# Transformer block: gated linear and dilated attention, squared-ReLU feed-forward

A Trainium2 kernel in Tile, and a series of changes to it. Each change is traced through the code, then its result is given.

The kernel projects the normed input, runs a gated linear attention stream beside dilated attention branches, mixes both through `w_out`, and applies a two-layer feed-forward with a squared ReLU. Most of the large products use a seven-product Strassen scheme, the second feed-forward layer uses the longer list `PRODUCTS`, and `mm3` multiplies operands that `split` has divided into a high and a low part. Nearly all of SBUF is one pool of 25 slots under tag `u`; PSUM is eight banks under four tags; intermediate results pass through DRAM tiles. PE multiplies, ScalarE and VectorE split and accumulate, and DMAs on the SP, GpSimd and ScalarE queues move data. The framework sets the semaphores from the order in which the code accesses each tile, and gives a slot back after a tile's last access.

## The inputs

The reference program's inputs, by name, type and shape:

~~~text
x: float32 [1, 2048, 1024]
attn_norm_g: float32 [1, 1024]
w_in: float32 [1, 1024, 3088]
gla_gate_w2: float32 [1, 16, 256]
gla_gate_b: float32 [1, 256]
gla_norm_g: float32 [1, 512]
rel_bias: float32 [32, 8]
w_out: float32 [1, 1024, 1024]
mlp_norm_g: float32 [1, 1024]
w_ff1: float32 [1, 1024, 4096]
w_ff2: float32 [1, 4096, 1024]
final_norm_g: float32 [1024]
~~~

## The kernel

This version passes the check below. Parts that the changes do not touch are left out, as marked.

~~~python
import math
from contextlib import ExitStack
import numpy as np
import concourse.bass as bass
import concourse.tile as tile
from concourse import mybir
from concourse.masks import make_identity
F32 = mybir.dt.float32
FR = mybir.dt.float32r
I32 = mybir.dt.int32
AF = mybir.ActivationFunctionType
OP = mybir.AluOpType
AX = mybir.AxisListType
S = 2048
D = 1024
NT = S // 128
HT = NT // 2
CH = D // 128
FF = 4096
EPS = 1e-6
BIG = 3e38
NEG = 1e30
GQ, GK, GV, GR, DQ, DK, DV = 0, 256, 512, 1024, 1552, 2064, 2576
DIL = (1, 4, 16)
SLOT = 2112
AHEAD, LAG = 3, 2
OTHER = [7, 9, 10, 11, 12, 13] + [14 * k + n for k in (1, 2, 3) for n in (0, 8, 10, 11, 12, 13)]
G0, GE = 8, 56
BANKS = {"a": 2, "c": 3, "d": 2, "o": 1}
SUMS = """14 = a00 + a02
# ... lines 31 to 57 left out
SUMS = [line.split() for line in SUMS.splitlines()]
EARLY, LATE = 5, 12
SINGLE = {0: "a10", 1: "a13", 2: "a32", 22: "a01"}
PRODUCTS = """1 . =00 +01 | +11
# ... lines 62 to 86 left out
def _product(line):
    left, right = line.split("|")
    sign, chained, *parts = left.split()
    read = lambda w: (w[0], int(w[1]), int(w[2]))
    return float(sign), chained == "c", [read(w) for w in parts], [read(w) for w in right.split()]
PRODUCTS = [_product(line) for line in PRODUCTS.splitlines()]
NPH = len(PRODUCTS)
RESIDUAL = {(0, 1): 5, (3, 0): 6, (0, 0): 7, (1, 0): 8, (3, 1): 9, (2, 1): 10, (1, 1): 11, (2, 0): 14}
MADE = [int(w[0]) for w in SUMS if w[0][0] != "t"]
AT = {p: i for i, p in enumerate(MADE + list(SINGLE))}
def emit(tc, a, stop=99):
    nc = tc.nc
    V, A, G, T, SP = nc.vector, nc.scalar, nc.gpsimd, nc.tensor, nc.sync
    es = ExitStack()
    const = es.enter_context(tc.tile_pool(name="const", bufs=1))
    up = es.enter_context(tc.tile_pool(name="up", bufs=1))
    psum = es.enter_context(tc.tile_pool(name="psum", bufs=1, space=bass.MemoryType.PSUM))
    dram = es.enter_context(tc.tile_pool(name="dram", bufs=1, space=bass.MemoryType.DRAM))
    def ps(tag):
        return psum.tile([128, 512], F32, name="ps_" + tag, tag=tag, bufs=BANKS[tag])
    def slot(name, dt=F32, n=SLOT):
        return up.tile([128, SLOT], dt, name=name, tag="u", bufs=25)[:, :n]
    def view(t, shape):
        n = int(np.prod(shape))
        names = "abcd"[:len(shape)]
        return t[:, :n].rearrange(f"p ({' '.join(names)}) -> p {' '.join(names)}", **dict(zip(names, shape)))
    def bcast_row(ap, n):
        return bass.AP(tensor=ap.tensor, offset=ap.offset, ap=[[0, 128], [1, n]])
    def mm3(out, sh, sl, mh, ml, first, last, **kw):
        T.matmul(out, sh, mh, start=first, stop=False, **kw)
        T.matmul(out, sl, mh, start=False, stop=False, **kw)
        T.matmul(out, sh, ml, start=False, stop=last, **kw)
    def token_rows(ap, c, row, width=D):
        return bass.AP(tensor=ap.tensor, offset=ap.offset + c * 128 * row,
                       ap=[[row, 16], [16 * row, 8], [1, width]])
    A.preload_act_table_set("natural_log_exp_and_others")
    ident = const.tile([128, 128], F32, name="ident")
    make_identity(nc, ident)
    perm = const.tile([128, 128], F32, name="perm")
# ... lines 126 to 128 left out
    pair = const.tile([128, 2], F32, name="pair")
# ... lines 130 to 132 left out
    stats = const.tile([128, 48], F32, name="stats")
# ... lines 134 to 141 left out
    def rstd_of(ssq, width, n=1, bias=eps):
        r = stat(n)
        A.activation(r, ssq, AF.Ln, bias=bias, scale=1.0 / width)
        A.activation(r, r, AF.Exp, scale=-0.5)
        return r
    def normed(src, dst, g):
        ss = stat()
        A.activation(dst, src, AF.Square, accum_out=ss)
        r = rstd_of(ss, D)
        V.scalar_tensor_tensor(dst, src, r, g, op0=OP.mult, op1=OP.mult)
    def split_transposed(src, dst, tags="cd"):
        for q in range(2):
            pv = view(ps(tags[q]), (4, 128))
# ... lines 155 to 159 left out
    def T_slots(name, n):
        return [[[view(slot(f"{name}{b}{q}{i}", FR), (4, 512)) for i in range(2)] for q in range(2)] for b in range(n)]
    def T_of(m, t):
        return lambda q: [m[t // 4][q][i][:, :, t % 4 * 128:t % 4 * 128 + 128] for i in range(2)]
    def T_at(m, c, b, cols=slice(0, 512)):
        return [m[b][c // 4][i][:, c % 4, cols] for i in range(2)]
    def log_sigmoid(e, p):
        A.activation(e, p, AF.Abs)
        A.activation(e, e, AF.Exp, scale=-1.0)
        A.activation(e, e, AF.Ln, bias=1.0)
        V.scalar_tensor_tensor(e, p, 0.0, e, op0=OP.min, op1=OP.subtract)
    gqD = dram.tile([2, 128, S], F32, name="gqD")
    gkD = dram.tile([2, 128, S], F32, name="gkD")
    gvD = dram.tile([S, 512], F32, name="gvD")
    srD = dram.tile([S, 512], F32, name="srD")
    glD = dram.tile([S, 256], F32, name="glD")
    qD = [dram.tile([128, 2, S], F32, name=f"qD{p}") for p in range(4)]
    kD = [dram.tile([128, 2, S], F32, name=f"kD{p}") for p in range(4)]
    vD = dram.tile([S, 512], F32, name="vD")
    vN = dram.tile([S, 512], F32, name="vN")
    boD = [[dram.tile([S, 132], F32, name=f"boD{p}_{b}") for b in range(2)] for p in range(4)]
    mixD = dram.tile([S, D], F32, name="mixD")
    hD = dram.tile([S, D], F32, name="hD")
    hTD = dram.tile([2, 7, 128, 4, 512], F32, name="hTD")
    actD = dram.tile([NPH, 128, 8, 2, 256], F32, name="actD")
    rowD = dram.tile([8, 3, 384], F32, name="rowD")
    rbD = [dram.tile([8, 128, 384], F32, name=f"rbD{d}") for d in range(3)]
# ... lines 187 to 191 left out
    small = const.tile([128, 96], F32, name="small")
    lows = [misc[:, 2 * D:2 * D + 50], small[:, :50].bitcast(FR)]
    GP = 1056
# ... lines 195 to 198 left out
    def stage():
        stg_at[0] = (stg_at[0] + 1) % 4
        return stg_ring[:, stg_at[0]]
    groups = [("dv", DV, 256), ("gr", GR, 264), ("dq", DQ, 128), ("dk", DK, 128), ("dq", DQ + 256, 128),
              ("dk", DK + 256, 128), ("gq", GQ, 128), ("gk", GK, 128), ("gv", GV, 256)]
    NG = len(groups)
# ... lines 205 to 215 left out
    TF = {j: [slot(f"tb{j}", FR) for _ in range(2 if j < 7 else 1)] for j in order}
    xt = slot("xt")
    TF[7].append(slot("wcomb", FR))
    TB = {j: [view(t, (4, 512)) for t in TF[j]] for j in order}
    xs = [t[:, D * q:D * q + D] for t in (xp, bp) for q in range(2)] + [c22[:, :D], last[:, :D]]
    xs += [xt[:, D * q:D * q + D] for q in range(2)]
    gD, wD = dram.tile([1, D], F32, name="gD"), dram.tile([17, 256], F32, name="wD")
    nTD = dram.tile([7, 128, 4, 512], F32, name="nTD")
    def raw_of(g, n):
        w = groups[g % NG][2]
        if w > 128:
            return raws[n][:, :, :, :w]
        return view(raw_slots[n][:, GP * (g % NG % 2):], (2, 4, 128))
    def load_w(g, n, k):
        if g < 2 * NG:
            _, c0, w = groups[g % NG]
            (SP if g < 2 or chained(g) else G).dma_start(raw_of(g, n)[:, k], w_in[:, 4 * k:4 * k + 4, c0 + n * w:c0 + n * w + w])
    def comb(at, w):
        t = view(combs[at % 3], (2, 4, max(w, 256)))
        return [t[:, q, :, :w] for q in range(2)]
# ... lines 236 to 268 left out
    FREE = {}
# ... lines 270 to 296 left out
    def outputs(g):
        if g == 0:
            return c11, c12, c21, CX
        return (c11, c22, c21, c12) if swapped[g] else (c11, c12, c21, c22)
# ... lines 301 to 339 left out
    def bank():
        banks[0] += 1
        return ps("acao"[banks[0] % 4])
    first_w = [[combs[1], TF[7][1]], [combs[0], combs[2]]]
    def prep_block(n, k):
        w = view(first_w[n][k], (2, 4, 256))
        split(w[:, 0], w[:, 1], raws[n][:, k, :, :256])
    def block(n, k, t):
# ... lines 348 to 351 left out
        B = TB[((1, 2), (4, 3))[t // 4][k]]
        W = view(first_w[n][k], (2, 4, 256))
# ... lines 354 to 361 left out
    def product(at, i):
# ... lines 363 to 370 left out
        B, W = TB[j], comb(at, w)
# ... lines 372 to 393 left out
            def done(*which, q=None):
                for t in range(i - e, i + 1):
                    for n, k in which:
                        finish(g, n, k, t, q)
# ... lines 398 to 435 left out
    def bias_rows():
        rb, oh, rbo = xp[:33, :8], view(xp[:33, 8:], (3, 384)), view(bp[:8], (3, 384))
        SP.dma_start(rb[:32], a["rel_bias"])
        SP.dma_start(oh, a["c_onehot"])
        V.memset(rb[32:33], NEG)
        yield
        V.tensor_scalar(rb[:32], rb[:32], -1.0, None, op0=OP.mult)
        for d in range(3):
            p = ps("d")
            T.matmul(p[:8, :384], rb, oh[:, d], start=True, stop=True)
            V.tensor_copy(rbo[:, d], p[:8, :384])
        SP.dma_start(rowD, rbo)
        yield
    def spread_bias(d, h):
        row = rowD[h:, d]
        tc.keep_in_program_order(
            SP.dma_start(rbD[d][h:h + 2].rearrange("h p n -> p h n"),
                         bass.AP(tensor=row.tensor, offset=row.offset, ap=[[0, 128], [3 * 384, 2], [1, 384]])))
    def split(hi, lo, src):
        A.activation(hi, src, AF.Copy)
        V.tensor_tensor(lo, src, hi.bitcast(F32), op=OP.subtract)
    def x_load(t, dst):
        SP.dma_start(dst, x2[t * 128:t * 128 + 128])
    X = {}
# ... lines 460 to 465 left out
    def x_scale(t, cs=slice(0, D)):
        V.scalar_tensor_tensor(xs[t][:, cs], xs[t][:, cs], X[t], CX[:, cs], op0=OP.mult, op1=OP.mult)
# ... lines 468 to 478 left out
    def parts(j, i):
        return [v[:, :, i * 128:i * 128 + 128] for v in TB[j]]
    def kept(t, pv):
        for q in range(2):
            A.activation(view(xs[t][:, 512 * q:], (4, 128)), pv[q], AF.Copy)
# ... lines 484 to 494 left out
    def sum_parts(i):
        for q in range(2):
            split(*parts(5 + q, i), view(xs[i + 4][:, 512 * q:], (4, 128)))
    def sixth_sum(i):
        b21, t2 = [view(xs[k][:, 512:], (4, 128)) for k in (i, i + 4)]
        V.tensor_tensor(b21, b21, t2, op=OP.subtract)
    def last_sums(i):
        b11, t2 = view(xs[i], (4, 128)), view(xs[i + 4][:, 512:], (4, 128))
        V.tensor_tensor(b11, t2, b11, op=OP.subtract)
    def second_half():
        b = [view(bp[:, 512 * q:], (4, 128)) for q in range(4)]
        for i in range(4):
            for k in range(2):
                x_load(8 + 4 * k + i, xp[:, D * k:D * k + D])
            yield
            for k in range(2):
                xt = xp[:, D * k:D * k + D]
                ss = stat()
                tc.keep_in_program_order(A.activation(bp[:, :D], xt, AF.Square, accum_out=ss))
                r = rstd_of(ss, D)
                V.scalar_tensor_tensor(xt, xt, r, gB, op0=OP.mult, op1=OP.mult)
            yield
            for k in range(2):
                for q, pv in enumerate(transposed(xp[:, D * k:], pin=True, by=perm)):
                    A.activation(b[2 * k + q], pv, AF.Copy)
                yield
            (b11, b21, b12, b22), (t2, t4, t3) = b, [view(xp[:, 512 * q:], (4, 128)) for q in range(3)]
            V.tensor_tensor(b12, b12, b11, op=OP.subtract)
            V.tensor_tensor(t2, b22, b12, op=OP.subtract)
            for j, v in ((2, b21), (1, b11), (5, b12), (6, t2), (3, b22), (4, t4), (7, t3)):
                if j == 5:
                    yield
                    V.tensor_tensor(t4, b21, t2, op=OP.subtract)
                    V.tensor_tensor(t3, t2, b11, op=OP.subtract)
                SP.dma_start(nTD[j - 1][:, :, i * 128:i * 128 + 128], v)
            yield
    pairs, outs = {}, {}
    def pin(ins, h):
        if h == 0:
            tc.keep_in_program_order(ins)
    def load_head(h):
        pr, hh = divmod(h, 2)
        t = pairs[h] = [slot("qs", FR, S)]
        pin(SP.dma_start(t[0].bitcast(F32), qD[pr][64 * hh:64 * hh + 64].rearrange("r d s -> (r d) s")), h)
        yield
        for part in range(2):
            t.append(slot(f"k{part + 1}", FR, S))
            rows = kD[pr][64 * hh:64 * hh + 64, part]
            pin(SP.dma_start(t[-1].bitcast(F32), bass.AP(tensor=rows.tensor, offset=rows.offset,
                                                         ap=[[2 * S, 64], [0, 2], [1, S]])), h)
            yield
# ... lines 546 to 556 left out
    with tc.manual_schedule(engines={nc.tensor.engine, nc.vector.engine, nc.scalar.engine, nc.gpsimd.engine}):
# ... lines 558 to 581 left out
        def turned(t):
            return transposed(xs[t], by=perm)
        def both(n, t):
            for k in range(2):
                block(n, k, t)
# ... lines 587 to 661 left out
        for i in range(2):
            split(*parts(4, i), view(xs[i][:, 512:], (4, 128)))
            split(*parts(7, i), view(xs[i], (4, 128)))
        taken(1, 4)
        both(1, 6)
        split(*parts(4, 2), view(xs[2][:, 512:], (4, 128)))
        split(*parts(7, 2), view(xs[2], (4, 128)))
        both(1, 7)
        taken(1, 6)
        split(*parts(4, 3), view(xs[3][:, 512:], (4, 128)))
        split(*parts(7, 3), view(xs[3], (4, 128)))
        both(1, 2)
        both(1, 3)
        prep(8)
        taken(1, 2)
    for l in lows:
        A.activation(l[:, 16:50:33], pair, AF.Copy, scale=0.0, bias=1.0)
    for q in range(2):
        A.activation(w2b[:, 128 * q:128 * q + 128], ident, AF.Copy, scale=0.0)
    A.activation(w2b[:50], w2raw.bitcast(F32), AF.Copy)
    V.tensor_tensor(w2raw, w2raw.bitcast(F32), w2b[:50].bitcast(F32), op=OP.subtract)
    SP.dma_start(w2b[33:50].bitcast(F32), w2raw[33:].bitcast(F32))
    for gT in gTs:
        A.activation(gT, ident, AF.Copy, scale=0.0)
    other, back, bias = second_half(), [], bias_rows()
    for at in range(7, len(jobs)):
        g = jobs[at][0]
        prep(at + 2)
        if at in (7 * NG - 7, 7 * NG - 6):
            back.extend(reload(2 * (at - 7 * NG + 7) + k) for k in range(2))
        for i in range(4 if groups[g % NG][2] > 128 else 1):
            ready = gated[:]
            product(at, i)()
            for t in ready:
                gate_product(t)
                gated.remove(t)
        if behind and chained(g):
            f, *args = behind.pop(0)
            f(*args)
        if back and at >= 7 * NG - 5:
            back.pop(0)()
            back.pop(0)()
        if at in OTHER:
            next(other)
        if at == len(jobs) - 14:
            heads = load_head(0)
        if at in (len(jobs) - 13, len(jobs) - 10, len(jobs) - 9):
            next(heads)
        if at in (7 * NG + 3, 7 * NG + 5):
            next(bias)
        if 7 * NG + 8 <= at < 7 * NG + 44 and at % 3 == 0:
            spread_bias(2 - (at - 7 * NG - 8) // 12, (at - 7 * NG - 8) // 3 % 4 * 2)
    if stop <= 1:
        es.close()
        return
    def load_v(pr, br, later=lambda n, f, *args: f(*args)):
        vt = view(slot("v"), (NT, 130))
        G.memset(vt[:, :, 0:130:129], 1.0)
        v = vt[:, :, 1:129]
        src = vD[:, pr * 128:pr * 128 + 128]
        if br == 0:
            SP.dma_start(v, src.rearrange("(t p) n -> p t n", p=128))
        elif br == 1:
            w = src.rearrange("(b x r i) n -> b x i r n", b=4, r=4, i=8)
# ... lines 726 to 731 left out
    def load_bias(d):
# ... lines 733 to 735 left out
        if d == 2:
            nb.append(view(t[:, 1024:], (4, 256)))
        for h in range(8):
            base = rbD[d][h]
            dst = nb[2][:, h] if d == 2 else nb[3][:, h % 4]
            SP.dma_start(dst, bass.AP(tensor=base.tensor, offset=base.offset + 127 + (256 - n),
                                      ap=[[383, 128], [1, n]]))
            if d == 0:
                G.tensor_copy(nb[0][:, h].rearrange("p (w r i) -> p w r i", w=2, r=16),
                              dst.rearrange("p (w i r) -> p w r i", w=2, r=16))
            elif d == 1:
                G.tensor_copy(nb[1][:, h].rearrange("p (w j i) -> p w j i", w=8, j=4),
                              dst.rearrange("p (w i j) -> p w j i", w=8, j=4))
    packed = {}
    def pack_q(h, br, part):
        if part == 0:
            packed[h, br] = slot("qp", FR, S)
        src, dst = pairs[h][0], packed[h, br]
        if br == 1:
            dst = dst[:, 512 * part:512 * part + 512].rearrange("e (r i) -> e i r", r=4)
            src = src[:, 512 * part:512 * part + 512].rearrange("e (i r) -> e i r", r=4)
        else:
            dst = dst.rearrange("e (r i) -> e r i", r=16)[:, 4 * part:4 * part + 4]
            src = src.rearrange("e (i r) -> e r i", r=16)[:, 4 * part:4 * part + 4]
        G.tensor_copy(dst, src)
    def windows(br, n):
        step = (1, 4, 1)[br]
        if br == 2:
            return n, [0]
        return (n, [0]) if n < step else (n - step, [0, 1])
# ... lines 766 to 774 left out
    def work(name):
        i = ring.get(name, 0)
        ring[name] = (i + 1) % 4
        return ring[name + "s"][:, i]
    class Unit:
        def __init__(self, b, ns):
            self.b, self.ns = b, ns
            self.blocks = []
        def scores(self):
# ... lines 784 to 786 left out
            O = self.b.O
# ... lines 788 to 847 left out
    def combine_load(pr, half):
        ts, u = slice(8 * half, 8 * half + 8), slot("cmb")
        R = [view(u[:, 1056 * b:], (8, 132)) for b in range(2)]
# ... lines 851 to 853 left out
    def combine(pr, t0, n, loaded, X):
        ts = slice(t0, t0 + n)
        R = [outs[pr, 0][:, ts], *[r[:, t0 % 8:t0 % 8 + n] for r in loaded]]
        at = (small if t0 < 8 else gst["small"])[:, t0 // 4 % 2 * 48 if n == 4 else 0:]
        E, Z, M = view(at, (3, n, 2)), view(at[:, 6 * n:], (2, n, 2)), view(at[:, 10 * n:], (n, 2))
        nm = [r[:, :, 130:132] for r in R]
        den = [r[:, :, 0:130:129] for r in R]
        W = X if pr == 3 else G
# ... lines 862 to 891 left out
    def issue_later(n, *args):
        due.append((clock[0] + n, args))
# ... lines 894 to 954 left out
    def gla_steps():
        gla_decay(0)
        yield
        gla_load(1)
        gla_scores(0)
        yield
        for t in range(NT):
            more = t + 1 < NT
            sg, sr = gst["sg"], gst["sr"][t % 2]
            A.activation(sg, sr, AF.Abs)
            A.activation(sg, sg, AF.Exp, scale=-1.0)
            if more:
                gla_decay(t + 1)
                yield
            st, at, eq, em = gst["SS"], gst["AT"], gst["eq"][t % 2], gst["em"][t % 2]
            gv, sr, o, ss = gst["gv"][t % 2], gst["sr"][t % 2], gst["o"][t % 2], gst["ss"][t % 2]
            po = view(ps("o"), (2, 256))
            for j in range(2):
                for s in range(2):
                    h, oh = 2 * j + s, po[:, j, s * 128:s * 128 + 128]
                    T.matmul(oh, eq[:, j, s], st[:, j], start=True, stop=False)
                    T.matmul(oh, at[:, h], gv[:, h * 128:h * 128 + 128], start=False, stop=True)
            A.activation(o.rearrange("p (j s) e -> p j (s e)", s=2), po, AF.Copy)
            for h in range(4):
                A.activation(gst["sq"], o[:, h], AF.Square, accum_out=ss[:, h:h + 1])
            A.activation(sg, sg, AF.Ln, bias=1.0)
            V.scalar_tensor_tensor(sg, sr, 0.0, sg, op0=OP.min, op1=OP.subtract)
            yield
            if more:
                kn = gst["kn"]
                pk = view(ps("o"), (2, 128))
                for j in range(2):
                    T.transpose(pk[:, j], em[:, j], ident)
                A.activation(kn, pk, AF.Copy)
                gla_load(t + 2)
                gla_load_v(t + 1)
                yield
                gla_scores(t + 1)
            lr = stat(4)
            A.activation(lr, ss, AF.Ln, bias=eps, scale=1.0 / 128)
            A.activation(lr, lr, AF.Copy, scale=-0.5)
            G.tensor_tensor(o, o, view(sr, (4, 128)), op=OP.mult)
            for h in range(4):
                A.activation(sg[:, h * 128:h * 128 + 128], sg[:, h * 128:h * 128 + 128], AF.Exp, bias=lr[:, h:h + 1])
            yield
            V.tensor_tensor(o, o, view(sg, (4, 128)), op=OP.mult)
            issue_later(4, token_rows(mixD, t, D, width=512), o.rearrange("p h e -> p (h e)"))
            if more:
                pi, w = view(ps("o"), (2, 256)), gst["w"][1 - t % 2]
                for j in range(2):
                    T.matmul(pi[:, j], kn[:, j], gv[:, j * 256:j * 256 + 256], start=True, stop=True)
                for s in range(2):
                    r = slice(64 * s, 64 * s + 64)
                    V.tensor_tensor(st[r], st[r], pi[r, :, s * 128:s * 128 + 128], op=OP.add)
                for j in range(2):
                    A.activation(st[:, j], st[:, j], AF.Copy, scale=w[:, j:j + 1])
                yield
    wo = a["w_out"].rearrange("o (c p) n -> p (o c) n", p=128)
    WO, WB, loaded = {}, {}, []
    def block_view(j, c):
        if (j, c // 2) not in WB:
            WB[j, c // 2] = view(slot(f"wb{j}", FR), (2, 2, 512))
        return [WB[j, c // 2][:, c % 2, i] for i in range(2)]
    def wo_part(j, c):
        if j in (2, 3):
            return [WO[c][:, i, 512 * (j - 2):512 * (j - 2) + 512] for i in range(2)]
        return block_view(j, c)
    def load_wo(n):
        for _ in range(n):
            c = (4, 0, 1, 5, 2, 3, 6, 7)[len(loaded)]
            loaded.append(c)
            raw = slot("woraw")[:, :D]
            SP.dma_start(raw, wo[:, c])
            if c < 4:
                for j, n in ((1, 0), (12, 1)):
                    hi, lo = block_view(j, c)
                    r = raw[:, 512 * n:512 * n + 512]
                    A.activation(hi, r, AF.Copy, scale=gn[:, c:c + 1])
                    V.scalar_tensor_tensor(lo, r, gn[:, c:c + 1], hi.bitcast(F32), op0=OP.mult, op1=OP.subtract)
            else:
                w = WO[c - 4] = view(slot("wo", FR), (2, D))
                split(w[:, 0], w[:, 1], raw)
    wtD = dram.tile([4, 128, 2 * D], F32, name="wtD")
    def sum_wo(c):
        raw = slot("wtsum")
        for k in range(2):
            SP.dma_start(raw[:, D * k:D * k + D], wo[:, c + 4 * k])
        yield
        A.activation(raw[:, :D], raw[:, :D], AF.Copy, scale=gn[:, c:c + 1])
        b11, b12, b21, b22 = [raw[:, 512 * k:512 * k + 512] for k in range(4)]
        for dst, x, y in ((b12, b12, b11), (b22, b22, b12), (b21, b21, b22), (b11, b22, b11)):
            G.tensor_tensor(dst, x, y, op=OP.subtract)
            yield
        issue_later(4, wtD[c], raw[:, :2 * D])
        yield
    def mix_wo(c):
        raw = slot("wtraw")
        for k in range(2):
            SP.dma_start(raw[:, D * k:D * k + D], wtD[c, :, D * k:D * k + D])
        for k, j in ((1, 5), (3, 6), (2, 4), (0, 7)):
            split(*block_view(j, c), raw[:, 512 * k:512 * k + 512])
    list(heads)
    for part in range(4):
        pack_q(0, 2, part)
    ring["pes"], ring["pts"] = view(slot("pe"), (4, 512)), view(slot("pt"), (4, 512))
# ... lines 1060 to 1065 left out
    def alternate(*streams):
        streams = list(streams)
        while streams:
            for x in list(streams):
                if next(x, streams) is streams:
                    streams.remove(x)
    def before(b):
        pr, hh = divmod(b.h, 2)
        if (pr, b.br) not in outs:
            outs[pr, b.br] = view(slot(f"O{b.br}"), (NT, 132))
        b.head, b.O = pairs[b.h], outs[pr, b.br]
    def after(b):
        pr, hh = divmod(b.h, 2)
        if hh and b.br:
            store_branch(pr, b.br, b.O)
        if hh and pr < 3:
            vs[pr + 1, b.br] = load_v(pr + 1, b.br, lambda n, *f: at_unit(clock[0] + AHEAD + 1 + 2 * n, *f))
    units = []
    plan = {}
    def at_unit(n, *f):
        plan.setdefault(n, []).append(f)
    got, running = {}, {}
    def combine_at(pr, t0, n, at, steps):
        if at is not None:
            at_unit(at + AHEAD, lambda: got.update({(pr, t0 // 8): combine_load(pr, t0 // 8)}))
        def step():
            if (pr, t0) not in running:
                running[pr, t0] = combine(pr, t0, n, got[pr, t0 // 8], V if pr == 3 and t0 % 8 else G)
            next(running[pr, t0], None)
        for k in steps:
            at_unit(k + AHEAD, step)
    for pr in range(4):
        seq = [(hh, br) for hh in range(2) for br in (2, 1, 0)]
        if pr == 3:
            seq = [(0, 2), (0, 1), (1, 2), (1, 1), (0, 0), (1, 0)]
        for hh, br in seq:
            b = Branch()
            b.h, b.br = 2 * pr + hh, br
            m = 4 if br == 2 else 2
            first = len(units)
            if br:
                for part in range(4) if first else ():
                    at_unit(first - 4 + part, pack_q, b.h, br, part)
            if br == 2 and first:
                pieces = load_head(b.h)
                for n in (13, 11, 8):
                    at_unit(first - n, lambda p: next(p), pieces)
                if hh == 0:
                    for half in range(2):
                        combine_at(pr - 1, 8 * half, 8, first - 2 + 7 * half, [first + 4 + 7 * half + n for n in range(8)])
            if (pr, br) != (3, 0):
                for n in range(0, NT, m):
                    units.append(Unit(b, range(n, n + m)))
            elif hh:
                for n in range(0, NT, 4):
                    for w in (was, b):
                        units.extend(Unit(w, range(n + k, n + k + 2)) for k in (0, 2))
                for n, at in ((0, 8), (4, 15), (8, 14), (12, 18)):
                    combine_at(3, n, 4, first + 5 + n // 8 if n % 8 == 0 else None, [first + at + k for k in range(4)])
            was = b
    NU = len(units)
    sums_wo = [x for c in range(4) for x in [sum_wo(c)] * 6]
    for n, x in enumerate(sums_wo):
        at_unit(8 + AHEAD + n, next, x)
    for i in range(8):
        at_unit(NU - 28 + 3 * i + AHEAD, load_wo, 1)
    gla = gla_steps()
    for k in range(-AHEAD, NU + LAG):
        tr, pv, sc = iter(()), iter(()), iter(())
        if 0 <= k < NU:
            tr = units[k].transpose()
        if 0 <= k - LAG:
            u = units[k - LAG]
            u.b.v = vs[u.b.h // 2, u.b.br]
            pv = u.values()
        if k + AHEAD < NU:
            u = units[k + AHEAD]
            if u.ns[0] == 0:
                before(u.b)
            sc = u.scores()
        issue(k)
        for f, *args in plan.get(k + AHEAD, ()):
            f(*args)
        alternate(pv, sc, tr)
        if k >= G0 and (k - G0) * GE // 100 > (k - G0 - 1) * GE // 100:
            next(gla, None)
        if 0 <= k - LAG:
            u = units[k - LAG]
            if u.ns[-1] == NT - 1:
                after(u.b)
            elif u.ns[-1] == HT - 1 and u.b.h % 2 and u.b.br == 1:
                store_branch(u.b.h // 2, 1, u.b.O, 0)
    for _ in gla:
        pass
    for k in range(NU + LAG + AHEAD, max(plan) + 1):
        for f, *args in plan.get(k, ()):
            f(*args)
    issue(NU + 99)
    if stop <= 2:
        es.close()
# ... lines 1166 to 1168 left out
    hb4 = [view(bb[:, 512 * q:], (4, 128)) for q in range(4)]
    rb, TF, TB = [], {}, {}
    norms = []
    def store_T(t, *which):
        half, i = t // HT, t % 4
        for j, q in which:
            SP.dma_start(hTD[half, j - 1][:, :, i * 128:i * 128 + 128], hb4[q] if isinstance(q, int) else q)
# ... lines 1176 to 1196 left out
    def token_pieces(half, first, pace):
# ... lines 1198 to 1201 left out
        def load(n):
            if n < 14:
                SP.dma_start(piece(n), hTD[half, order[n // 2] - 1][:, 2 * (n % 2):2 * (n % 2) + 2].rearrange("p c s -> p (c s)"))
        def step(at):
            if at == first - 4:
                while len(rb) < 2:
                    rb.append(slot("rb"))
                for n in range(4):
                    load(n)
            for n in parts_at.get(at, ()):
                j = order[n // 2]
                if j not in TF:
                    TF[j] = [slot(f"hb{j}", FR) for _ in range(2)]
                    TB[j] = [view(v, (4, 512)) for v in TF[j]]
                cs = slice(1024 * (n % 2), 1024 * (n % 2) + 1024)
                split(*[v[:, cs] for v in TF[j]], piece(n))
                load(n + 4)
        return step
    tiles = [8 * half + i + 4 * k for half in range(2) for i in range(4) for k in range(2)]
    mxs, xhs = {}, {}
    def load_mix(p):
        if p < 8:
            u = mxs[p] = view(slot("mx"), (2, D))
            for e in range(2):
                t = tiles[2 * p + e]
                to = D - 128 if t < 8 else D
                for cs in (slice(0, 512), slice(512, to)) if p == 0 else (slice(0, to),):
                    SP.dma_start(u[:, e, cs], mixD[t * 128:t * 128 + 128, cs])
    def load_x(p, pin=False):
        if p < 8:
            u = xhs[p] = view(slot("xh"), (2, D))
            for e in range(2):
                t = tiles[2 * p + e]
                ins = SP.dma_start(u[:, e], x2[t * 128:t * 128 + 128])
                if pin:
                    tc.keep_in_program_order(ins)
    def mix_block(p, e, q, tag):
        t = tiles[2 * p + e]
        pv = view(ps(tag), (4, 128))
        for k in range(4):
            of = mxs[p][:, e, (4 * q + k) * 128:(4 * q + k + 1) * 128]
            T.transpose(pv[:, k], outs[3, 0][:, t, 1:129] if t < 8 and 4 * q + k == 7 else of, ident)
        return pv
    w1 = a["w_ff1"].rearrange("o (c p) n -> p (o c) n", p=128)
    NP = FF // 256
    order = (1, 2, 6, 5, 7, 3, 4)
    apart = [(g, j) for g in range(2) for j in order]
    mixed = [(0, 1), (0, 2), (0, 6), (1, 1), (0, 5), (1, 2), (0, 7), (1, 6), (0, 3), (1, 5), (0, 4), (1, 7), (1, 3), (1, 4)]
    jobs1 = [(g + n, j) for g in range(0, 2 * NP, 2) for n, j in (mixed if g in (0, NP - 2, NP) else apart)]
    raw1, combs1, acc1 = [], [], []
    def load_w1(g, halves=(0, 1)):
        if g < 2 * NP:
            if len(raw1) < 2:
                raw1.append(view(slot("w1raw"), (CH, 256)))
            g0 = g % NP * 256
            for k in halves:
                G.dma_start(raw1[g % 2][:, 4 * k:4 * k + 4], w1[:, 4 * k:4 * k + 4, g0:g0 + 256])
    def prep1(at):
        if at >= len(jobs1):
            return
        g, j = jobs1[at]
        if not combs1:
            combs1.extend(view(c[:, 1024 * q:], (2, 4, 128)) for c in [slot("w1comb", FR) for _ in range(2)]
                          for q in range(2))
        r = raw1[g % 2]
        (a11, a12), (a21, a22) = [[r[:, 4 * k:4 * k + 4, n * 128:n * 128 + 128] for k in range(2)] for n in range(2)]
        c = combs1[at % 4]
        split(c[:, 0], c[:, 1], {1: a11, 2: a12, 6: a11, 5: a21, 7: a11, 3: a12, 4: a22}[j])
        if j == 2:
            V.tensor_tensor(a21, a21, a22, op=OP.add)
            V.tensor_tensor(a11, a21, a11, op=OP.subtract)
            V.tensor_tensor(a12, a12, a11, op=OP.subtract)
        if j == 6:
            V.tensor_tensor(a11, a22, a11, op=OP.subtract)
        if j in (7, 4):
            load_w1(g + 2, (0,) if j == 7 else (1,))
    tags = list("acdcadco")
    def bank():
        tags.append(tags.pop(0))
        return ps(tags[-1])
    xs1, ring1, even, odd, sums1, banks = [], [], [], [], [], {}
    def act_block(name, cs):
        i, k = int(name[1]), int(name[2])
        t, lo = divmod(i, 2)
        return cs[k % 2][:, 2 * (k // 2) + t, 256 * lo:256 * lo + 256]
    def act_sums(half, q, cs, which):
        if not ring1:
            ring1.extend([view(slot("ring1"), (8, 256)), view(xs1[0][:, 1024:], (4, 256))])
        outs_, temps = ring1
        for name, _, x, op, y in which:
            at = MADE.index(int(name)) if name[0] != "t" else None
            value = lambda v: (act_block(v, cs) if v[0] == "a" else temps[:, int(v[1])] if v[0] == "t"
                               else outs_[:, MADE.index(int(v)) % 8])
            dst = temps[:, int(name[1])] if at is None else outs_[:, at % 8]
            V.tensor_tensor(dst, value(x), value(y), op=OP.add if op == "+" else OP.subtract)
            if at is not None and at % 2:
                SP.dma_start(actD[at - 1:at + 1, :, q, half].rearrange("r p s -> p r s"), outs_[:, at % 8 - 1:at % 8 + 1])
            yield
    def product1(at):
        g, j = jobs1[at]
        half, gh = divmod(g, NP)
        q, par = divmod(gh, 2)
        if not xs1:
            xs1.append(slot("xs1"))
        cs = even if par == 0 else odd
        if len(cs) < (2, 1)[par]:
            cs.append(view(slot("acc1"), (4, 512)))
        C4 = cs[q % len(cs)]
        X = xs1[0][:, 512 * par:512 * par + 512]
        c11, c12, c21, c22 = [C4[:, n] for n in range(4)]
        both = (even[q % len(even)], C4)
        if j in (1, 2, 5):
            banks[par, j] = bank()
        p = banks[par, {6: 1, 7: 1, 4: 1, 3: 5}.get(j, j)]
        B, W = TB[j], combs1[at % 4]
        for c in range(4):
            mm3(p, W[:, 0, c], W[:, 1, c], B[0][:, c], B[1][:, c], c == 0 and j in (1, 2, 5), c == 3,
                skip_group_check=True)
        def square(v):
            A.activation(v, v, AF.Relu)
            A.activation(v, v, AF.Square)
        def single(n):
            for r, name in SINGLE.items():
                if int(name[2]) % 2 == par and 2 * (int(name[2]) // 2) + int(name[1]) // 2 == n:
                    SP.dma_start(actD[AT[r], :, q, half], act_block(name, both))
        if j in (1, 6, 5):
            A.activation(c22 if j == 5 else X, p, AF.Copy)
# ... lines 1329 to 1336 left out
        elif j == 3:
# ... lines 1338 to 1340 left out
            if par:
                sums1.append(act_sums(half, q, both, SUMS[EARLY:LATE]))
        else:
            A.activation(c21, p, AF.Relu)
            A.activation(c21, c21, AF.Square)
            single(2)
            sums1.append(act_sums(half, q, both, SUMS[LATE:] if par else SUMS[:EARLY]))
    def some_sums(n=3):
        for _ in range(n):
            while sums1 and next(sums1[0], 0) == 0:
                sums1.pop(0)
    order = (1, 2, 6, 5, 7, 3, 4)
    combs0, raw0, held0 = [], [], {}
    def raw_block(p, e, q):
        if p < 8:
            if not raw0:
                raw0.append(view(slot("ar"), (4, 4, 128)))
            A.activation(raw0[0][:, 2 * e + q], mix_block(p, e, q, "c"), AF.Copy)
    def prep0(g):
        if g >= 56:
            return
        if not combs0:
            combs0.extend(view(c[:, 1024 * q:], (2, 4, 128)) for c in [slot("mcomb", FR) for _ in range(3)]
                          for q in range(2))
        a11, a12, a21, a22 = [raw0[0][:, n] for n in range(4)]
        j, c = order[g % 7], combs0[g % 6]
        split(c[:, 0], c[:, 1], {1: a11, 2: a12, 6: a11, 5: a21, 7: a11, 3: a12, 4: a22}[j])
        if j == 2:
            V.tensor_tensor(a21, a21, a22, op=OP.add)
            V.tensor_tensor(a11, a21, a11, op=OP.subtract)
            V.tensor_tensor(a12, a12, a11, op=OP.subtract)
        if j == 6:
            V.tensor_tensor(a11, a22, a11, op=OP.subtract)
    def row_done(p, e):
        t = tiles[2 * p + e]
        SP.dma_start(hD[t * 128:t * 128 + 128], xhs[p][:, e])
        norms.append((norm_row, xhs[p][:, e], t))
        if e:
            norms.append((norm_sums, t, xhs[p]))
    def next_norm():
        if norms:
            f, *args = norms.pop(0)
            f(*args)
    def product0(g):
        p, j = g // 7, order[g % 7]
        if j in (1, 2, 5):
            held0[j] = ps({1: "a", 2: "o", 5: "d"}[j])
        b = held0[{6: 1, 7: 1, 4: 1, 3: 5}.get(j, j)]
        c = combs0[g % 6]
        for k in range(4):
            mm3(b, c[:, 0, k], c[:, 1, k], *wo_part(j, k), k == 0 and j in (1, 2, 5), k == 3, skip_group_check=True)
        e, n = {1: (0, 0), 2: (0, 0), 6: (0, 1), 3: (0, 1), 5: (1, 1), 7: (1, 1), 4: (1, 0)}[j]
        x = xhs[p][:, e, 512 * n:512 * n + 512]
        V.tensor_tensor(x, b, x, op=OP.add)
        if j in (3, 4):
            row_done(p, j == 4)
    def plain_rows(p, e):
        m = view(slot("mT", FR), (2, CH, 128))
        for q in range(2):
            split(*[m[:, i, 4 * q:4 * q + 4] for i in range(2)], mix_block(p, e, q, "c"))
        return m
    load_mix(0)
    nxt = plain_rows(0, 0)
    for at in range(4):
        p, e = divmod(at, 2)
        m = nxt
        if at == 0:
            load_x(0, True)
            tc.keep_in_program_order(SP.dma_start(gM, bcast_row(a["mlp_norm_g"], D)))
        if at in (0, 2):
            nxt = plain_rows(p, 1)
# ... lines 1412 to 1436 left out
    for g in range(14, 56):
        p, i = divmod(g, 7)
        prep0(g + 3)
        product0(g)
        if i in (0, 1, 5):
            next_norm()
        if i == 2:
            load_x(p + 1)
            raw_block(p + 1, 0, 0)
            raw_block(p + 1, 1, 0)
        if i == 3:
            raw_block(p + 1, 0, 1)
        if i == 4:
            raw_block(p + 1, 1, 1)
            load_mix(p + 2)
        half0(g - 56)
        if g in (49, 54):
            load_w1(int(g > 49))
        if g >= 54:
            prep1(g - 54)
    w2 = a["w_ff2"].rearrange("o (c p) n -> p (o c) n", p=128)
    out2 = a["out"].rearrange("o s d -> (o s) d")
    raw_a, comb_a, raw_b, comb_b, state, fin = [], [], [], [], [], {}
    LAST = 4 * NPH
    def load_a(n, by=SP):
        if n < 2 * NPH:
            p, k = divmod(n, 2)
            if len(raw_a) < 2:
                raw_a.append(view(slot("ra"), (4, 512)))
            by.dma_start(raw_a[n % 2], actD[AT[p], :, 4 * k:4 * k + 4].rearrange("p q h s -> p q (h s)"))
    def prep_a(n):
        if n >= LAST:
            return
        if len(comb_a) < 3:
            comb_a.append(view(slot("ca", FR), (2, 2, 512)))
        c, r = comb_a[n % 3], raw_a[n // 2 % 2][:, n % 2 * 2:n % 2 * 2 + 2]
        if PRODUCTS[n // 4][0] > 0:
            split(c[:, 0], c[:, 1], r)
        else:
            A.activation(c[:, 0], r, AF.Copy, scale=-1.0)
            V.scalar_tensor_tensor(c[:, 1], r, -1.0, c[:, 0].bitcast(F32), op0=OP.mult, op1=OP.subtract)
        if n % 2:
            wanted.append(n // 2 + 2)
    fetched, wanted = {}, []
    def w2_part(n, k, m):
        first = 8 * (n % 4) + 2 * (k % 2) + k // 2
        return w2[:, first:first + 5:4, 512 * m:512 * m + 512]
    def state_of(n):
        if len(state) < 2:
            state.extend(view(slot("bs"), (4, 512)) for _ in range(2))
        return state[n % 4 // 2][:, n % 2 * 2:n % 2 * 2 + 2]
    def fetch_b(n):
        if n >= LAST:
            return
        if not raw_b:
            raw_b.extend(view(v[:, 1024 * e:], (2, 512)) for v in [slot("rb2") for _ in range(2)] for e in range(2))
        fetched[n] = []
        for op, k, m in PRODUCTS[n // 4][2]:
# ... lines 1495 to 1594 left out
    for ph, (_, chained, _, _) in enumerate(PRODUCTS):
        if not chained:
            held2[ph % 2] = [ps(t) for t in ("acdc", "adco")[ph % 2]]
        P = held2[ph % 2]
# ... lines 1599 to 1622 left out
def _order():
    r, i = np.divmod(np.arange(128), 8)
    return 16 * i + r
def _buckets(dist):
    n = np.maximum(dist, 0)
    large = 16 + (np.log(np.maximum(n, 1) / 16) / math.log(2048 / 16) * 16).astype(np.int32)
    return np.where(n < 16, n, np.minimum(large, 31)).astype(np.int32)
# ... lines 1630 to 1643 left out
_INS = ["x", "attn_norm_g", "w_in", "gla_gate_w2", "gla_gate_b", "gla_norm_g", "rel_bias", "w_out",
        "mlp_norm_g", "w_ff1", "w_ff2", "final_norm_g"]
def build(nc, inputs, stop=99):
# ... lines 1647 to 1650 left out
    for name, v in arrays.items():
        aps[name] = nc.dram_tensor(name, v.shape, mybir.dt.from_np(v.dtype), kind="ExternalInput").ap()
    aps["out"] = nc.dram_tensor("out", (1, S, D), F32, kind="ExternalOutput").ap()
# ... lines 1654 to 1664 left out
~~~

## The check

Each version is built for the chip and then run in the instruction-level simulator with its race detector on. The run must end, and the outputs must be finite and agree with the reference within bounds. A version can fail by a data race (a PSUM bank conflict among them), a semaphore race, a deadlock, NaN or inf, wrong values, a read of memory that it has not written, or a refusal by the build. The simulator fills memory that was never written with NaN and refuses most reads of bytes that still belong to an earlier tile. Tile gives a tile its slot at its first write; tiles of one tag take their slots in the order in which the code first writes them, while other ready work may be reordered; a deadlock over slots is found when the kernel is built.

## Change 1, to the kernel above

~~~diff
--- before.py
+++ after.py
@@ -1386,7 +1386,7 @@
         if j in (1, 2, 5):
             held0[j] = ps({1: "a", 2: "o", 5: "d"}[j])
         b = held0[{6: 1, 7: 1, 4: 1, 3: 5}.get(j, j)]
-        c = combs0[g % 6]
+        c = combs0[g % 4]
         for k in range(4):
             mm3(b, c[:, 0, k], c[:, 1, k], *wo_part(j, k), k == 0 and j in (1, 2, 5), k == 3, skip_group_check=True)
         e, n = {1: (0, 0), 2: (0, 0), 6: (0, 1), 3: (0, 1), 5: (1, 1), 7: (1, 1), 4: (1, 0)}[j]
@@ -1450,7 +1450,7 @@
             raw_block(p + 1, 1, 1)
             load_mix(p + 2)
         half0(g - 56)
-        if g in (49, 54):
+        if g in (49, 53):
             load_w1(int(g > 49))
         if g >= 54:
             prep1(g - 54)
~~~

The change makes `product0` index `combs0` modulo 4 while `prep0` keeps modulo 6, and issues the second `load_w1` at `g == 53` instead of 54. Two things are to be checked: whether the piece of `combs0` that `product0(g)` reads is the one that `prep0(g)` filled, and whether the slot for the second `raw1` tile can come free at its new place in the order of first writes.

`prep0` fills `combs0[g % 6]`, and the loop issues `prep0(g + 3)` before `product0(g)`. `product0` now reads `combs0[g % 4]`. The two indices agree only where g modulo 12 is 0 to 3. At g = 14 and 15 both give 2 and 3. At g = 16 the split for `order[2]`, product 6, stands in piece 4, but `product0(16)` reads piece 0.

Piece 0 was filled at g = 15 by `prep0(18)`, for `order[4]`, product 7. PE therefore multiplies the left factor of product 7 by `wo_part(6, k)`, and `V.tensor_tensor(x, b, x, op=OP.add)` adds the result. The piece is written and ordered, so nothing stops the run. Of the 42 products from 14 to 55, 28 read a piece of another product.

`load_w1(1)` now asks for its slot after `product0(53)`. `product0(54)` and `product0(55)` need no new slot: the pieces that they read, 2 and 3, were filled at g = 47 and 48. They can release `WO` and `wb4` while the load waits, so no circle forms. The mixed rows in `hD` are finite and wrong.

Verdict: it gives wrong values.

Result: the version gave wrong values.

~~~text
output 0 (1, 2048, 1024): relative error 1.098e+00 (under 2e-2 is asked for); farthest at (0, 1868, 962): 36.80904769897461 for -15.980108261108398
~~~

## Change 2, to the kernel above

This one passes the check and is taken as given; a later change starts from it.

~~~diff
--- before.py
+++ after.py
@@ -683,6 +683,25 @@
     SP.dma_start(w2b[33:50].bitcast(F32), w2raw[33:].bitcast(F32))
     for gT in gTs:
         A.activation(gT, ident, AF.Copy, scale=0.0)
+    wo = a["w_out"].rearrange("o (c p) n -> p (o c) n", p=128)
+    wsD = {j: dram.tile([2, 128, 2, 2, 512], F32, name=f"wsD{j}") for j in (1, 12)}
+    def split_wo():
+        raw, pieces = view(slot("wsum"), (2, D)), view(slot("wsplit", FR), (2, 2, 512))
+        for c in range(2):
+            G.dma_start(raw[:, c], wo[:, c])
+        yield
+        for n in range(8):
+            c, h = divmod(n, 2)
+            p = pieces[:, h]
+            r = raw[:, c % 2, 512 * h:512 * h + 512]
+            w = gn[:, c:c + 1] if c < 4 else 1.0
+            tc.keep_in_program_order(A.activation(p[:, 0], r, AF.Copy, scale=w))
+            V.scalar_tensor_tensor(p[:, 1], r, w, p[:, 0].bitcast(F32), op0=OP.mult, op1=OP.subtract)
+            G.dma_start(wsD[((1, 12), (2, 3))[c // 4][h]][c % 4 // 2, :, c % 2], p.bitcast(F32))
+            if h and c < 2:
+                G.dma_start(raw[:, c % 2], wo[:, c + 2])
+            yield
+    of_wo = split_wo()
     other, back, bias = second_half(), [], bias_rows()
     for at in range(7, len(jobs)):
         g = jobs[at][0]
~~~

## Change 3, on top of change 2

This one passes the check and is taken as given; later changes start from it.

~~~diff
--- before.py
+++ after.py
@@ -722,6 +722,11 @@
             back.pop(0)()
         if at in OTHER:
             next(other)
+        if at == 7 * NG + 18:
+            next(of_wo)
+        if NG + 3 <= g < NG + 7 and jobs[at][1] in (6,):
+            for _ in range(2):
+                next(of_wo)
         if at == len(jobs) - 14:
             heads = load_head(0)
         if at in (len(jobs) - 13, len(jobs) - 10, len(jobs) - 9):
@@ -1028,42 +1033,40 @@
                 for j in range(2):
                     A.activation(st[:, j], st[:, j], AF.Copy, scale=w[:, j:j + 1])
                 yield
-    wo = a["w_out"].rearrange("o (c p) n -> p (o c) n", p=128)
-    WO, WB, loaded = {}, {}, []
+    WO, WB = {}, {}
     def block_view(j, c):
         if (j, c // 2) not in WB:
             WB[j, c // 2] = view(slot(f"wb{j}", FR), (2, 2, 512))
         return [WB[j, c // 2][:, c % 2, i] for i in range(2)]
+    def load_parts(j, h):
+        t = slot(f"wb{j}", FR, 2048)
+        WB[j, h] = view(t, (2, 2, 512))
+        SP.dma_start(t.bitcast(F32), wsD[j][h].rearrange("p c i n -> p (c i n)"))
     def wo_part(j, c):
         if j in (2, 3):
             return [WO[c][:, i, 512 * (j - 2):512 * (j - 2) + 512] for i in range(2)]
         return block_view(j, c)
-    def load_wo(n):
-        for _ in range(n):
-            c = (4, 0, 1, 5, 2, 3, 6, 7)[len(loaded)]
-            loaded.append(c)
+    def load_wo(c):
+        if isinstance(c, tuple):
+            load_parts(*c)
+        else:
             raw = slot("woraw")[:, :D]
             SP.dma_start(raw, wo[:, c])
-            if c < 4:
-                for j, n in ((1, 0), (12, 1)):
-                    hi, lo = block_view(j, c)
-                    r = raw[:, 512 * n:512 * n + 512]
-                    A.activation(hi, r, AF.Copy, scale=gn[:, c:c + 1])
-                    V.scalar_tensor_tensor(lo, r, gn[:, c:c + 1], hi.bitcast(F32), op0=OP.mult, op1=OP.subtract)
-            else:
-                w = WO[c - 4] = view(slot("wo", FR), (2, D))
-                split(w[:, 0], w[:, 1], raw)
+            w = WO[c - 4] = view(slot("wo", FR), (2, D))
+            split(w[:, 0], w[:, 1], raw)
     wtD = dram.tile([4, 128, 2 * D], F32, name="wtD")
     def sum_wo(c):
         raw = slot("wtsum")
         for k in range(2):
             SP.dma_start(raw[:, D * k:D * k + D], wo[:, c + 4 * k])
         yield
+        yield
         A.activation(raw[:, :D], raw[:, :D], AF.Copy, scale=gn[:, c:c + 1])
         b11, b12, b21, b22 = [raw[:, 512 * k:512 * k + 512] for k in range(4)]
-        for dst, x, y in ((b12, b12, b11), (b22, b22, b12), (b21, b21, b22), (b11, b22, b11)):
+        for n, (dst, x, y) in enumerate(((b12, b12, b11), (b22, b22, b12), (b21, b21, b22), (b11, b22, b11))):
             G.tensor_tensor(dst, x, y, op=OP.subtract)
-            yield
+            if n != 2:
+                yield
         issue_later(4, wtD[c], raw[:, :2 * D])
         yield
     def mix_wo(c):
@@ -1147,7 +1150,7 @@
     for n, x in enumerate(sums_wo):
         at_unit(8 + AHEAD + n, next, x)
     for i in range(8):
-        at_unit(NU - 28 + 3 * i + AHEAD, load_wo, 1)
+        at_unit(NU - 28 + 3 * i + AHEAD, load_wo, (4, (1, 0), (12, 0), 5, (1, 1), (12, 1), 6, 7)[i])
     gla = gla_steps()
     for k in range(-AHEAD, NU + LAG):
         tr, pv, sc = iter(()), iter(()), iter(())
~~~

## Change 4, on top of change 3

~~~diff
--- before.py
+++ after.py
@@ -733,8 +733,8 @@
             next(heads)
         if at in (7 * NG + 3, 7 * NG + 5):
             next(bias)
-        if 7 * NG + 8 <= at < 7 * NG + 44 and at % 3 == 0:
-            spread_bias(2 - (at - 7 * NG - 8) // 12, (at - 7 * NG - 8) // 3 % 4 * 2)
+        if 7 * NG + 7 <= at < 7 * NG + 19:
+            spread_bias(2 - (at - 7 * NG - 7) // 4, (at - 7 * NG - 7) % 4 * 2)
     if stop <= 1:
         es.close()
         return
@@ -1270,7 +1270,7 @@
     apart = [(g, j) for g in range(2) for j in order]
     mixed = [(0, 1), (0, 2), (0, 6), (1, 1), (0, 5), (1, 2), (0, 7), (1, 6), (0, 3), (1, 5), (0, 4), (1, 7), (1, 3), (1, 4)]
     jobs1 = [(g + n, j) for g in range(0, 2 * NP, 2) for n, j in (mixed if g in (0, NP - 2, NP) else apart)]
-    raw1, combs1, acc1 = [], [], []
+    raw1, acc1 = [], []
     def load_w1(g, halves=(0, 1)):
         if g < 2 * NP:
             if len(raw1) < 2:
@@ -1282,12 +1282,9 @@
         if at >= len(jobs1):
             return
         g, j = jobs1[at]
-        if not combs1:
-            combs1.extend(view(c[:, 1024 * q:], (2, 4, 128)) for c in [slot("w1comb", FR) for _ in range(2)]
-                          for q in range(2))
         r = raw1[g % 2]
         (a11, a12), (a21, a22) = [[r[:, 4 * k:4 * k + 4, n * 128:n * 128 + 128] for k in range(2)] for n in range(2)]
-        c = combs1[at % 4]
+        c = combs0[(at + 56) % 6]
         split(c[:, 0], c[:, 1], {1: a11, 2: a12, 6: a11, 5: a21, 7: a11, 3: a12, 4: a22}[j])
         if j == 2:
             V.tensor_tensor(a21, a21, a22, op=OP.add)
@@ -1335,7 +1332,7 @@
         if j in (1, 2, 5):
             banks[par, j] = bank()
         p = banks[par, {6: 1, 7: 1, 4: 1, 3: 5}.get(j, j)]
-        B, W = TB[j], combs1[at % 4]
+        B, W = TB[j], combs0[(at + 56) % 6]
         for c in range(4):
             mm3(p, W[:, 0, c], W[:, 1, c], B[0][:, c], B[1][:, c], c == 0 and j in (1, 2, 5), c == 3,
                 skip_group_check=True)
@@ -1472,7 +1469,7 @@
             raw_block(p + 1, 1, 1)
             load_mix(p + 2)
         half0(g - 56)
-        if g in (49, 54):
+        if g in (49, 53):
             load_w1(int(g > 49))
         if g >= 54:
             prep1(g - 54)
~~~

The change drops `combs1` so that `prep1` and `product1` continue in the six pieces of `combs0`, issues `spread_bias` at twelve consecutive jobs, and moves a `load_w1` earlier. Two things are to be checked: whether 25 slots of tag `u` hold three `mcomb` tiles beside everything live during `product1`, and whether the index `(at + 56) % 6` keeps each split apart from pieces still to be read.

`len(cs) < (2, 1)[par]` gives two `acc1` tiles to `even` and one to `odd`. `C4 = cs[q % len(cs)]` first picks `even[1]`, so that it is first written, when q = 1, at g = 2. By then tag `u` holds 14 `hb` tiles, 2 `rb`, 2 `w1raw`, 1 `xs1`, 1 `ring1`, `even[0]`, `odd[0]` and 3 `mcomb`: 25 of 25. The second even `acc1` is the 26th.

None of the 25 comes back. `product1` now reads all three `mcomb` tiles to its last job; the `hb`, `rb` and `w1raw` tiles serve later groups and the second half; `xs1`, `ring1`, `even[0]` and `odd[0]` serve later q. The later even groups need `X`, which comes back only when the results of g = 2 have gone into `C4`, and while they wait they keep their PSUM banks. That write waits for a slot, and every slot waits for accesses behind that write.

The index is sound. `prep1(0)` takes piece 2, last read by `product0(50)`, `prep1(1)` takes piece 3, last read by `product0(51)`, and products 54 and 55 read pieces 0 and 1. The build stops on the slots.

Verdict: it deadlocks.

Result: the version deadlocked.

~~~text
DeadlockException: Deadlock detected!
Tile acc1_11359 (needed by I-11707, InstTensorTensor from kernel.py::1349) is waiting for a slot of tag 'u' of pool 'up' (bufs=25); all of that tag's slots are held by acc1_11337, acc1_11440, hb1_11219, hb1_11220, hb2_11258, hb2_11259, hb3_11503, hb3_11504, hb4_11542, hb4_11543, hb5_11352, hb5_11353, hb6_11304, hb6_11305, hb7_11430, hb7_11431, mcomb_10137, mcomb_10138, mcomb_10139, rb_11099, rb_11100, ring1_11602, w1raw_11183, w1raw_11279, xs1_11336.
If the tiles on a line above must be live at the same time, raise bufs= for their tag or give some of them another tag.
  line 1680, in kernel: arrays = build(nc, inputs)
  line 1673, in build: with tile.TileContext(nc, schedule_with_timeline_sim=True) as tc:
~~~

## Change 5, on top of change 3

~~~diff
--- before.py
+++ after.py
@@ -733,8 +733,8 @@
             next(heads)
         if at in (7 * NG + 3, 7 * NG + 5):
             next(bias)
-        if 7 * NG + 8 <= at < 7 * NG + 44 and at % 3 == 0:
-            spread_bias(2 - (at - 7 * NG - 8) // 12, (at - 7 * NG - 8) // 3 % 4 * 2)
+        if 7 * NG + 7 <= at < 7 * NG + 19:
+            spread_bias(2 - (at - 7 * NG - 7) // 4, (at - 7 * NG - 7) % 4 * 2)
     if stop <= 1:
         es.close()
         return
@@ -1060,13 +1060,11 @@
         for k in range(2):
             SP.dma_start(raw[:, D * k:D * k + D], wo[:, c + 4 * k])
         yield
-        yield
         A.activation(raw[:, :D], raw[:, :D], AF.Copy, scale=gn[:, c:c + 1])
         b11, b12, b21, b22 = [raw[:, 512 * k:512 * k + 512] for k in range(4)]
-        for n, (dst, x, y) in enumerate(((b12, b12, b11), (b22, b22, b12), (b21, b21, b22), (b11, b22, b11))):
+        for dst, x, y in ((b12, b12, b11), (b22, b22, b12), (b21, b21, b22), (b11, b22, b11)):
             G.tensor_tensor(dst, x, y, op=OP.subtract)
-            if n != 2:
-                yield
+            yield
         issue_later(4, wtD[c], raw[:, :2 * D])
         yield
     def mix_wo(c):
~~~

The change issues `spread_bias` at twelve consecutive jobs and returns `sum_wo` to one yield after its loads and one after each subtraction. Two things are to be checked: whether the new `spread_bias` calls cover every `rbD` row pair and read `rowD` after `bias_rows` has written it, and whether `sum_wo` still reaches `issue_later` within its six `next` calls, with each `wtD` block stored before `mix_wo` reads it.

`at - 7 * NG - 7` runs from 0 to 11. The quotient by 4 gives d = 2, 1, 0, and the remainder times 2 gives h = 0, 2, 4, 6, so twelve calls write `rbD[d][h:h + 2]` for all three tables and all eight heads. The second `next(bias)`, at `7 * NG + 5`, issues `SP.dma_start(rowD, rbo)`; the first `spread_bias` follows at `7 * NG + 7`. `rowD` is a tracked DRAM tile, so the read waits for the write's full completion count, which the Trainium skill's page "DMA: Bandwidth & Descriptors" names as the sign that the data has landed.

`sum_wo` now yields once after its loads, four times after its subtractions and once after `issue_later`: six, and `sums_wo` lists each generator six times. The yields in the version it starts from were 1 + 1 + 3 + 1, also six. The store is queued by the sixth `next` in both, at the same unit, so its place ahead of `mix_wo` does not move. The scaling and the first three subtractions run one `next` earlier, in the same order on the same `raw`, and no new tile is asked for.

Verdict: it passes the check.

Result: the version passed the check.

## Change 6, on top of change 3

~~~diff
--- before.py
+++ after.py
@@ -722,19 +722,14 @@
             back.pop(0)()
         if at in OTHER:
             next(other)
-        if at == 7 * NG + 18:
-            next(of_wo)
-        if NG + 3 <= g < NG + 7 and jobs[at][1] in (6,):
-            for _ in range(2):
-                next(of_wo)
         if at == len(jobs) - 14:
             heads = load_head(0)
         if at in (len(jobs) - 13, len(jobs) - 10, len(jobs) - 9):
             next(heads)
         if at in (7 * NG + 3, 7 * NG + 5):
             next(bias)
-        if 7 * NG + 8 <= at < 7 * NG + 44 and at % 3 == 0:
-            spread_bias(2 - (at - 7 * NG - 8) // 12, (at - 7 * NG - 8) // 3 % 4 * 2)
+        if 7 * NG + 7 <= at < 7 * NG + 19:
+            spread_bias(2 - (at - 7 * NG - 7) // 4, (at - 7 * NG - 7) % 4 * 2)
     if stop <= 1:
         es.close()
         return
~~~

The change removes the calls of `next(of_wo)` from the job loop and issues `spread_bias` at twelve consecutive jobs. Two things are to be checked: whether `wsD` holds the split blocks of `w_out` by the time `load_parts` reads them, and whether the new `spread_bias` calls cover every `rbD` row pair and read `rowD` after `bias_rows` has written it.

`of_wo = split_wo()` only makes a generator; its body runs under `next(of_wo)`. The version it starts from advanced it once at `7 * NG + 18` and twice at product 6 of each of four groups: nine calls, for the opening loads and the blocks n = 0 to 7. The diff deletes both places. With them go the writes to `wsD`, which stand in that body as `G.dma_start(wsD[((1, 12), (2, 3))[c // 4][h]]...`.

The readers stay. The second entry planned for `load_wo` is `(1, 0)`, so `load_parts(1, 0)` issues a DMA from `wsD[1][0]`, 128 rows of 2,048 elements. There is no writer for the framework to order it behind, and the simulator's DRAM still holds NaN in every one of them. The same holds for `(12, 0)`, `(1, 1)` and `(12, 1)`. A chip would multiply by whatever those bytes held.

The `spread_bias` calls are sound: counts 0 to 11 give d = 2, 1, 0 with h = 0, 2, 4, 6, from `7 * NG + 7`, after `rowD` is written at `7 * NG + 5`. The read of `wsD` decides.

Verdict: it produces NaN or inf.

Result: the version produced NaN or inf.

~~~text
NonfiniteError: wsD1_820 has 262144 nan elements, 100%
~~~
